# A change to a kernel

A Trainium2 kernel in raw Bass. Each change is traced through the code before it is run; then its result is given, and at the end why.

## The inputs

From the reference program:

~~~python
D_MODEL = 1024
BATCH = 1
SEQ = 256
DEPTH = 2
MEM_LEN = 256
HEAD_DIM = 64
ROPE_THETA = 500000.0
ROPE_DIM = HEAD_DIM // 4
NORM_EPS = 1e-5
POOL_WINDOWS = (2, 4, 8, 16)
POOL_GROUPS = 4
POOL_GROUP_DIM = D_MODEL // 16
POOL_DIM = POOL_GROUPS * POOL_GROUP_DIM
MOBA_HEADS = (D_MODEL - POOL_DIM) // HEAD_DIM
MOBA_DIM = MOBA_HEADS * HEAD_DIM
MOBA_BLOCK = 256
MOBA_TOPK = 3
MOBA_QC = 16
AB_IN = POOL_DIM + 3 * MOBA_DIM
NSA_HEADS = D_MODEL // HEAD_DIM
NSA_GROUPS = 4
NSA_HPG = NSA_HEADS // NSA_GROUPS
NSA_KV_DIM = NSA_GROUPS * HEAD_DIM
CMP_LEN = 32
CMP_STRIDE = 16
CMP_HIDDEN = 4 * HEAD_DIM
SLC_BLOCK = 64
SLC_TOPN = 16
WINDOW = 512
NSA_QC = 32
FORCE_SCORE = 1e4
C_IN = NSA_HEADS * HEAD_DIM + 6 * NSA_KV_DIM + 3 * NSA_HEADS
XA_HEADS = 4
XA_DIM = XA_HEADS * HEAD_DIM
D_FF = 2816
N_EXPERTS = 8
TOP_K = 2
D_FF_EXPERT = 3584
N_EVEN = (DEPTH + 1) // 2
N_ODD = DEPTH // 2
kernel_name = 'hybrid_pool_moba_nsa_moe_decoder'
~~~

The reference program's inputs, by name, type and shape:

~~~text
x: float32 [1, 256, 1024]
mem: float32 [1, 256, 1024]
positions: int32 [256]
norm_g: float32 [2, 3, 1024]
mem_g: float32 [1024]
final_g: float32 [1024]
w_in_ab: float32 [1, 1024, 2560]
pool_w: float32 [1, 4, 64, 64]
pool_scale: float32 [1, 256]
w_out_ab: float32 [1, 1024, 1024]
ffn_w_gate: float32 [1, 1024, 2816]
ffn_w_up: float32 [1, 1024, 2816]
ffn_w_down: float32 [1, 2816, 1024]
w_in_c: float32 [1, 1024, 2608]
cmp_pe_k: float32 [1, 32, 64]
cmp_pe_v: float32 [1, 32, 64]
cmp_k_w1: float32 [1, 2048, 256]
cmp_k_w2: float32 [1, 256, 64]
cmp_v_w1: float32 [1, 2048, 256]
cmp_v_w2: float32 [1, 256, 64]
w_out_c: float32 [1, 1024, 1024]
router_w: float32 [1, 1024, 8]
moe_w_gate: float32 [1, 8, 1024, 3584]
moe_w_up: float32 [1, 8, 1024, 3584]
moe_w_down: float32 [1, 8, 3584, 1024]
xa_wq: float32 [2, 1024, 256]
xa_wkv: float32 [2, 1024, 512]
xa_wo: float32 [2, 256, 1024]
~~~

## The kernel

This version passes the check below. Parts that the changes do not touch are left out, as marked.

~~~python
import math
from contextlib import ExitStack, contextmanager
import numpy as np
import concourse.bass as bass
from concourse import mybir
F32 = mybir.dt.float32
F32R = mybir.dt.float32r
BF16 = mybir.dt.bfloat16
I32 = mybir.dt.int32
U32 = mybir.dt.uint32
ALU = mybir.AluOpType
ACT = mybir.ActivationFunctionType
AX = mybir.AxisListType.X
P = 128
D = 1024
S = 256
TT = S // P
KD = D // P
DH = 64
# ... lines 20 to 29 left out
NCMP = (S - CMP_LEN) // CMP_STRIDE + 1
# ... lines 31 to 36 left out
NE = 8
# ... lines 38 to 42 left out
PARTS = 4
# ... lines 44 to 61 left out
class Tally:
    def __init__(self):
        self.n, self.i, self.per = {}, None, {}
    def value(self, sem):
        n = self.n.get(sem.name, 0)
        per = self.per.get(sem.name, 0)
        return n if self.i is None or not per else self.i * per + n
    def next(self, sem, k=1):
        self.n[sem.name] = self.n.get(sem.name, 0) + k
        return self.value(sem)
    @contextmanager
    def loop(self, eng, start, count, per):
        before = dict(self.n)
# ... lines 75 to 90 left out
def build(nc, x, mem, positions, norm_g, mem_g, final_g, w_in_ab, pool_w, pool_scale, w_out_ab,
# ... lines 92 to 95 left out
    with ctx:
        def sb(name, shape, dt=F32):
            return ctx.enter_context(nc.sbuf_tensor(name, shape, dt))
        def sem(name):
            return ctx.enter_context(nc.semaphore(name))
        ring = sb("ring", [P, RING, SLOT])
        xs = sb("xs", [P, TT, D])
# ... lines 103 to 105 left out
        hT_lo = sb("hT_lo", [P, KD, S], F32R)
        ident = sb("ident", [P, P])
        identb = sb("identb", [P, P], BF16)
        causal = sb("causal", [P, P], BF16)
        cmask = sb("cmask", [P, TT, 4, NCMP])
# ... lines 111 to 120 stand in the diff
        pscale = small[:, 7 * KD:7 * KD + 2]
        pe_kv = small[:, 7 * KD + 2:NROWS].rearrange("p (v j) -> p v j", v=2)
        pw = sb("pw", [P, 2, DH])
        w2 = sb("w2", [P, 2, 2, DH])
        rw = sb("rw", [P, KD, NE])
# ... lines 126 to 138 left out
        rstd = sb("rstd", [P, TT])
# ... lines 140 to 143 left out
        coef = sb("coef", [P, 8])
        sg = sb("sg", [P, TT, 48])
# ... lines 146 to 156 stand in the diff
        most = sb("most", [P, 2])
        rounds = sb("rounds", [P, 1], I32)
# ... lines 159 to 161 left out
        turned_x = ExitStack()
        hT = turned_x.enter_context(nc.sbuf_tensor("hT", [P, KD, S], F32))
# ... lines 164 to 170 stand in the diff
        sc = first_kv[:, 0:480].rearrange("p (t h n) -> p t h n", t=TT, h=16)
        ec = first_kv[:, 480:960].rearrange("p (t h n) -> p t h n", t=TT, h=16)
# ... lines 173 to 187 left out
        moe_g, fin_g = flat_band[:, 0:D], flat_band[:, D:2 * D]
# ... lines 189 to 197 left out
        X = flat_band[:, :].rearrange("p (v f g n j) -> p v f g n j", v=2, f=2, g=GROUPS, n=16)
# ... lines 199 to 215 left out
        x_hi = sb("x_hi", [P, KD, P], F32R)
        x_lo = sb("x_lo", [P, KD, P], F32R)
        a_hi = sb("a_hi", [P, 4, P], F32R)
# ... lines 219 to 224 stand in the diff
        rows_in = h[:, 0, :]
        token_rows = nc.dram_tensor("token_rows", (S, D), F32).ap()
        ps = ctx.enter_context(nc.psum_tensor("ps", [P, 8, 512], F32))
# ... lines 228 to 232 left out
        first_weights = [sem(f"first_weights_{q}") for q in range(PARTS)]
        weights_used = sem("weights_used")
        act_turn_full, act_turn_done = sem("act_turn_full"), sem("act_turn_done")
        dve_turn_full, dve_turn_done = sem("dve_turn_full"), sem("dve_turn_done")
        scores_ready, nmax_ready, probs_ready = sem("scores_ready"), sem("nmax_ready"), sem("probs_ready")
# ... lines 238 to 243 left out
        dve_step, act_step = sem("dve_step"), sem("act_step")
        squared, rms_ready, rstd_ready = sem("squared"), sem("rms_ready"), sem("rstd_ready")
# ... lines 246 to 251 left out
        rT_ready = [sem("rT_ready_act"), sem("rT_ready_dve")]
        h_ready = sem("h_ready")
        angles_ready, tables_ready = sem("angles_ready"), sem("tables_ready")
        gains_loaded = sem("gains_loaded")
# ... lines 256 to 264 left out
        x_hi_ready, x_lo_ready = sem("x_hi_ready"), sem("x_lo_ready")
# ... lines 266 to 268 left out
        f_part_used = sem("f_part_used")
        ffn_added = sem("ffn_added")
# ... lines 271 to 276 stand in the diff
        rows_asked = sem("rows_asked")
        scattered, added = sem("scattered"), sem("added")
# ... lines 279 to 282 left out
        def rows(w, r0, k):
            return w[bass.ds(r0, k * P), :].rearrange("(k p) n -> p k n", p=P)
# ... lines 285 to 297 left out
        FFN_FIRST = len(HEAD_UNITS)
        FFN_LOOP = FFN_FIRST + 1
# ... lines 300 to 305 stand in the diff
            FIRST_ORDER += [("g", s), ("u", s), ("d", s - 1)]
        LOOP_ORDER = FIRST_ORDER[:2] + [("d", LAST)] + FIRST_ORDER[2:]
# ... lines 308 to 311 left out
        FIRST_PARTS = PARTS * len(FIRST_ORDER)
# ... lines 313 to 361 left out
        def _(sp):
# ... lines 363 to 392 left out
            sp.dma_start(xs[:, :, :], x[0].rearrange("(t p) d -> p t d", p=P)).then_inc(x_loaded, 16)
# ... lines 394 to 411 left out
            def ring_free(unit):
                if unit < RING:
                    sp.wait_ge(weights_used, t.value(weights_used) + unit - RING + 2)
                else:
                    sp.wait_ge(lo_ready, t.value(lo_ready) - PARTS * (RING - 1))
# ... lines 417 to 430 left out
            sp.wait_ge(routed, 1)
            n_more = sp.value_load(rounds[0:1, 0:1], min_val=NE - 1, max_val=2 * NE - 1)
# ... lines 433 to 444 left out
        def _(pool):
            steps = [0]
            def step(ins):
                ins.then_inc(pool_step, 1)
                steps[0] += 1
                pool.wait_ge(pool_step, steps[0])
# ... lines 451 to 453 left out
            step(pool.affine_select(out=ident[:, :], in_=zeros[:, 0:P], compare_op=ALU.not_equal, fill=1.0,
                                    base=0, pattern=[[-1, P]], channel_multiplier=1))
# ... lines 456 to 461 left out
            step(pool.affine_select(out=identb[:, :], in_=zeros[:, 0:P], compare_op=ALU.not_equal, fill=1.0,
                                    base=0, pattern=[[-1, P]], channel_multiplier=1))
            step(pool.affine_select(out=causal[:, :], in_=zeros[:, 0:P], compare_op=ALU.is_ge, fill=-BIG,
                                    base=0, pattern=[[-1, P]], channel_multiplier=1))
            for hd in range(4):
                step(pool.affine_select(out=cmask[:, :, hd, :], in_=zeros[:, 0:TT * NCMP].rearrange("p (t n) -> p t n", t=TT),
                                        compare_op=ALU.is_ge, fill=-BIG, base=-(CMP_LEN - 1),
                                        pattern=[[P, TT], [-CMP_STRIDE, NCMP]], channel_multiplier=1))
            step(pool.memset(of_head[:, :], 1.0))
            step(pool.affine_select(out=of_head[:, :], in_=of_head[:, :], compare_op=ALU.is_ge, fill=0.0,
                                    base=0, pattern=[[-NCMP, 8]], channel_multiplier=1))
            step(pool.affine_select(out=of_head[:, :], in_=of_head[:, :], compare_op=ALU.is_ge, fill=0.0,
                                    base=NCMP - 1, pattern=[[NCMP, 8]], channel_multiplier=-1))
# ... lines 475 to 481 stand in the diff
                for tt in range(TT):
                    step(pool.tensor_scalar(band[:, g, tt, 0:16], counts[:, :], 1.0 / w, None, ALU.max))
                step(pool.affine_select(out=band[:, g, :, :], in_=band[:, g, :, :], compare_op=ALU.is_ge, fill=0.0,
                                        base=0, pattern=[[-P, TT], [1, S]], channel_multiplier=-1))
                step(pool.affine_select(out=band[:, g, :, :], in_=band[:, g, :, :], compare_op=ALU.is_ge, fill=0.0,
                                        base=w - 1, pattern=[[P, TT], [-1, S]], channel_multiplier=1))
            for g in range(4):
                for tt in range(TT):
                    step(pool.tensor_tensor(band[:, g, tt, tt * P:(tt + 1) * P], band[:, g, tt, tt * P:(tt + 1) * P],
                                            ident[:, :], ALU.subtract))
            pool.nop().then_inc(consts_ready, 1)
            pool.wait_ge(pv_done, 2 * (MOBA_UNITS + 1 + 2 + 8))
            pool.dma_start(moe_g, norm_g[1, 2].partition_broadcast(P)).then_inc(gains_loaded, 16)
            pool.dma_start(fin_g, final_g.partition_broadcast(P)).then_inc(gains_loaded, 16)
            t = Tally()
            def fetch():
# ... lines 498 to 509 stand in the diff
        def _(pe):
            t = Tally()
            def clear():
                for full, done in ((act_turn_full, act_turn_done), (dve_turn_full, dve_turn_done), (pv_full, pv_done)):
                    if t.value(full):
                        pe.wait_ge(done, t.value(full))
# ... lines 516 to 531 left out
            def turn_half(of, half, stands=None, follows=True):
                if stands is not None:
                    stands()
                if follows:
                    turned_stand()
                clear()
                for j in range(2):
                    for n in range(2):
                        for tt in range(TT):
                            k = 4 * half + 2 * j + n
                            mm = pe.transpose(ps[:, 4 + j, (n * TT + tt) * P:(n * TT + tt + 1) * P],
                                              of[:, tt, k * P:(k + 1) * P], ident[:, :])
                    mm.then_inc(xT_full, 1)
                    t.next(xT_full)
# ... lines 546 to 548 left out
            def x_stands():
# ... lines 550 to 577 left out
            def project(n, fresh=None, needs=None, after={}, between=None):
                each = PART // n if n >= P else KD
                b = [acc(tt) for tt in range(TT)]
                for q, ks in enumerate([range(k, min(k + each, KD)) for k in range(0, KD, each)]):
                    if fresh is not None:
                        pe.wait_ge(hT_lo_ready, fresh + ks[-1] // 2 + 1)
# ... lines 584 to 591 left out
            def turned_q(fresh):
                b = [acc(pr) for pr in range(2)]
                for q in range(2):
# ... lines 595 to 597 left out
                    for k in range(4 * q, 4 * q + 4):
                        if k % 2 == 0:
                            pe.wait_ge(hT_lo_ready, fresh + k // 2 + 1)
# ... lines 601 to 667 left out
            def scores(q_of, k_of, is_causal):
# ... lines 669 to 762 left out
            def pool_weights():
                pe.wait_ge(pooled_ready, 1)
                for pr in range(2):
                    for j in range(2):
                        half = slice(j * DH, (j + 1) * DH)
# ... lines 768 to 806 left out
            fresh = t.value(xT_full)
            project(512, after={1: lambda: turn_half(xs, 0, x_before)})
            cross(0, fresh)
            fresh = t.value(xT_full) - 2
# ... lines 811 to 858 left out
            fresh = t.value(xT_full)
# ... lines 860 to 895 left out
            def compressed():
# ... lines 897 to 906 left out
                mm.then_inc(dve_turn_full, 1)
                t.next(dve_turn_full)
            def cmp_scores():
# ... lines 910 to 917 left out
                mm.then_inc(dve_turn_full, 1)
# ... lines 919 to 949 left out
            pe.wait_ge(dve_turn_done, t.value(dve_turn_full))
# ... lines 951 to 974 left out
            pe.wait_ge(dve_turn_done, k1)
# ... lines 976 to 996 left out
            pe.wait_ge(probs_ready, 2 * scores.k)
# ... lines 998 to 1000 left out
            fresh = t.value(xT_full)
# ... lines 1002 to 1039 stand in the diff
                    mm = pe.matmul(ps[:, 7, S:S + 1], sel[:, tt, :], token[:, tt:tt + 1], start=(tt == 0), stop=(tt == TT - 1))
                mm.then_inc(row_of_full, 1)
            def turn_rows():
                pe.wait_ge(rows_landed, t.next(rows_landed, 16))
                for k in range(KD):
                    mm = pe.transpose(ps[:, 2 + k // 4, (k % 4) * P:(k % 4 + 1) * P], rows_in[:, k * P:(k + 1) * P], ident[:, :])
                mm.then_inc(gathered, 1)
# ... lines 1047 to 1060 left out
            def part(terms, bnks, first_, last):
# ... lines 1062 to 1064 left out
                for (hi, lo, at), bnk in zip(terms, bnks):
                    w_h = w_hi[:, st, at:at + 512]
                    pe.matmul(ps[:, bnk, :], hi, w_h, start=first_ and (bnk != part.open), stop=False, skip_group_check=True)
                    part.open = bnk
                    pe.matmul(ps[:, bnk, :], lo, w_h, start=False, stop=False, skip_group_check=True)
                pe.wait_ge(lo_ready, t.value(lo_ready))
                for (hi, lo, at), bnk in zip(terms, bnks):
                    mm = pe.matmul(ps[:, bnk, :], hi, w_lo[:, st, at:at + 512], start=False, stop=last, skip_group_check=True)
# ... lines 1073 to 1080 stand in the diff
            def e_down(first_, last):
                for q in range(PARTS):
                    part.open = None
                    part([(a_hi[:, q, :], a_lo[:, q, :], c * 512) for c in range(2)], (0, 1), first_ and q == 0,
                         last and q == PARTS - 1)
            def e_turn():
                pe.wait_ge(e_act_ready, t.next(e_act_ready))
                for kc in range(4):
# ... lines 1089 to 1101 stand in the diff
                    if s or not first_:
                        pe.wait_ge(a_hi_ready, t.value(e_turned))
                        pe.wait_ge(a_lo_ready, t.value(e_turned))
                        if s == 1 and not first_:
# ... lines 1106 to 1111 stand in the diff
                            pe.wait_ge(selT_ready, t.value(selT_full))
                        else:
# ... lines 1114 to 1126 stand in the diff
                expert(False)
            pe.wait_ge(a_hi_ready, t.value(e_turned))
# ... lines 1129 to 1136 left out
        def _(sc_):
            t = Tally()
            def step(ins):
                ins.then_inc(act_step, 1)
                sc_.wait_ge(act_step, t.next(act_step))
            def turned_block(dst, n=512, rows_=P, scale=1.0):
                sc_.wait_ge(act_turn_full, t.next(act_turn_full))
                sc_.activation(dst, ps[0:rows_, 4, 0:n], ACT.Copy, scale=scale).then_inc(act_turn_done, 1)
# ... lines 1145 to 1147 left out
            def high(slot, q, width=PART):
# ... lines 1149 to 1151 left out
                sc_.activation(f_w_hi[:, high.k % F_STAGES, 0:width], ring[:, slot % RING, q * PART:q * PART + width],
                               ACT.Copy).then_inc(f_hi_ready, 1)
# ... lines 1154 to 1161 left out
            def turn_half(gain, half):
                for j in range(2):
                    pair_in(gain, 4 * half + 2 * j, 4 + j)
            def squares(c, of=xs, into=ss):
                if c:
                    sc_.wait_ge(squared, t.value(squared))
                for tt in range(TT):
                    half = of[:, tt, c * 512:(c + 1) * 512]
# ... lines 1170 to 1186 left out
            def exps(a, buf, is_causal, between=None, scale=None):
                for tt in range(TT):
# ... lines 1189 to 1193 left out
                    for c in range(4):
                        ins = sc_.activation(pr[:, c, :], ps[:, 2 * tt + c // 2, c % 2 * keys:(c % 2 + 1) * keys], ACT.Exp,
                                             bias=nmax[:, a % 2, 4 * tt + c:4 * tt + c + 1],
                                             scale=1.0 if scale is None else scale[:, tt:tt + 1])
                    ins.then_inc(probs_ready, 1)
# ... lines 1199 to 1202 left out
            def y_high(ks):
                sc_.wait_ge(xT_full, t.next(xT_full))
                sc_.activation(hT_hi[:, ks, :], ps[:, 5, :].rearrange("p (k s) -> p k s", k=2), ACT.Copy).then_inc(hT_hi_ready, 1)
            def k_stands(layer):
                sc_.wait_ge(act_turn_full, t.next(act_turn_full))
                sc_.activation(x_kT[layer], ps[:, 4, :].rearrange("p (j s) -> p j s", j=2), ACT.Copy, scale=SCALE).then_inc(act_turn_done, 1)
            def cross(layer, slot, then=None):
# ... lines 1210 to 1222 left out
                sc_.activation(x_qT[:, 0, :], ps[:, (c - 1) % 2, 0:S], ACT.Copy).then_inc(acc_free[0], 1)
                sc_.activation(first_table[:, :], half_pi[:, :], ACT.Exp)
                high(slot + 1, 1)
                sc_.wait_ge(rstd_ready, t.next(rstd_ready))
# ... lines 1227 to 1348 left out
            def silus(s):
                for tt in range(TT):
                    sc_.activation(sgate[:, tt * FSTEP:(tt + 1) * FSTEP], ps[:, bank_of(s) + tt, 0:FSTEP], ACT.Silu,
                                   scale=rstd[:, tt:tt + 1]).then_inc(silu_ready, 1)
# ... lines 1353 to 1365 left out
            sc_.wait_ge(rstd_ready, t.next(rstd_ready))
# ... lines 1367 to 1459 left out
            for half in range(2):
                sc_.wait_ge(xT_full, t.value(xT_full) + 1)
                t.next(xT_full, 2)
                for n in range(2):
                    k = 4 * half + n
                    ins = sc_.activation(hT[:, k, :], ps[:, 4, n * S:(n + 1) * S], ACT.Copy, scale=gT[:, 5, k:k + 1])
                ins.then_inc(rT_ready[0], 1)
                squares(half)
# ... lines 1468 to 1475 stand in the diff
                        sc_.wait_ge(weights_ready[slot], t.next(weights_ready[slot], 16))
                    n = t.value(hi_ready)
                    if not isinstance(n, int) or n >= STAGES:
                        sc_.wait_ge(part_used, n - STAGES + 1)
                    sc_.activation(w_hi[:, high_e.k % STAGES, :], raw(slot, q), ACT.Copy).then_inc(hi_ready, 1)
# ... lines 1481 to 1483 left out
            def save_x():
                sc_.wait_ge(gathered, t.next(gathered))
                sc_.activation(x_hi[:, :, :].rearrange("p (b a) c -> p b (a c)", b=2), ps[:, 2:4, :], ACT.Copy).then_inc(x_hi_ready, 1)
            def save_down():
                sc_.activation(out_hi[:, :].rearrange("p (c n) -> p c n", c=2), ps[:, 0:2, :], ACT.Copy).then_inc(out_hi_ready, 1)
            def e_save_turned():
                sc_.wait_ge(e_turned, t.next(e_turned))
                sc_.activation(a_hi[:, :, :].rearrange("p a b -> p (a b)"), ps[:, 6, :], ACT.Copy).then_inc(a_hi_ready, 1)
            def expert(slots, first_):
                for s in range(ESTEPS):
# ... lines 1494 to 1496 left out
                    if s == 1 and not first_:
                        sc_.wait_ge(part_used, t.value(hi_ready) - PARTS)
                        save_down()
                    if s == 5:
                        sc_.wait_ge(selT_full, t.next(selT_full))
                        sc_.activation(selT[:, :], ps[:, 7, 0:S], ACT.Copy).then_inc(selT_ready, 1)
                    high_e(slots["u", s])
                    sc_.wait_ge(part_used, t.value(hi_ready) - PARTS)
                    sc_.activation(e_gate[:, :], ps[:, 4, :], ACT.Silu).then_inc(e_silu_ready, 1)
                    if s or not first_:
# ... lines 1507 to 1514 stand in the diff
            high_e(END_SLOT)
            sc_.wait_ge(part_used, t.value(hi_ready))
            save_down()
            for tt in range(TT):
                sc_.wait_ge(last_added, tt + 1)
                sc_.activation(h[:, tt, :], xs[:, tt, :], ACT.Square, scale=D ** -0.5, accum_out=ss[:, 0, tt:tt + 1]).then_inc(squared, 1)
# ... lines 1521 to 1523 left out
        def _(ve):
            t = Tally()
            def step(ins):
                ins.then_inc(dve_step, 1)
                ve.wait_ge(dve_step, t.next(dve_step))
            def turned_block(dst, n=512, scale=None):
                ve.wait_ge(dve_turn_full, t.next(dve_turn_full))
# ... lines 1531 to 1534 left out
                ins.then_inc(dve_turn_done, 1)
            def low(slot, q, width=PART):
# ... lines 1537 to 1540 left out
                ve.tensor_tensor(f_w_lo[:, st, 0:width], ring[:, slot % RING, q * PART:q * PART + width],
                                 f_w_hi[:, st, 0:width].bitcast(F32), ALU.subtract).then_inc(f_lo_ready, 1)
# ... lines 1543 to 1551 left out
            def turn_half(gain, half):
                for j in range(2):
                    pair_in(gain, 4 * half + 2 * j, 4 + j)
            def root(into=rstd):
                ve.wait_ge(rms_ready, t.next(rms_ready))
                ve.reciprocal(into[:, :], rms[:, :]).then_inc(rstd_ready, 1)
                ve.wait_ge(rstd_ready, t.next(rstd_ready))
# ... lines 1559 to 1568 left out
            def add_x(tt, c, full, n):
                part = xs[:, tt, c * 512:(c + 1) * 512]
                ve.tensor_tensor(part, ps[:, acc(tt, full, n), :], part, ALU.add).then_inc(acc_free[tt], 1)
# ... lines 1572 to 1607 left out
            def y_low(ks):
                t.next(xT_full)
                ve.wait_ge(hT_hi_ready, t.next(hT_hi_ready))
                ve.tensor_tensor(hT_lo[:, ks, :], ps[:, 5, :].rearrange("p (k s) -> p k s", k=2),
                                 hT_hi[:, ks, :].bitcast(F32), ALU.subtract).then_inc(hT_lo_ready, 1)
# ... lines 1613 to 1870 left out
            def compressed():
                ve.wait_ge(dve_turn_full, t.next(dve_turn_full))
                for par in range(2):
                    half = slice(par * DH, (par + 1) * DH)
# ... lines 1875 to 1880 left out
                ve.nop().then_inc(dve_turn_done, 1)
                ve.nop().then_inc(cmp_kv_ready, 1)
            def cmp_shift():
                ve.wait_ge(dve_turn_full, t.next(dve_turn_full))
# ... lines 1885 to 1888 left out
                ins.then_inc(dve_turn_done, 1)
                ve.wait_ge(dve_turn_done, t.value(dve_turn_full))
# ... lines 1891 to 1893 left out
                ve.tensor_tensor(flat, flat, cmx[:, 0, :].unsqueeze(2).to_broadcast([P, 32, NCMP]), ALU.subtract).then_inc(cmp_shifted, 1)
            sgv = sg[:, :, :].rearrange("p t (h b) -> p t h b", b=3)
            def cmp_weigh():
# ... lines 1897 to 1903 left out
                ve.tensor_tensor(flat, flat, cmx[:, 3, :].unsqueeze(2).to_broadcast([P, 32, NCMP]), ALU.mult).then_inc(cmp_probs, 1)
# ... lines 1905 to 1971 left out
            for half in range(2):
                ve.wait_ge(xT_full, t.next(xT_full, 2))
                for n in range(2):
                    k = 4 * half + 2 + n
                    ins = ve.tensor_scalar(hT[:, k, :], ps[:, 5, n * S:(n + 1) * S], gT[:, 5, k:k + 1], None, ALU.mult)
                ins.then_inc(rT_ready[1], 1)
                if half == 0:
                    add_x(1, 1, f_part_used, parts)
# ... lines 1980 to 2028 stand in the diff
                    ve.wait_ge(hi_ready, t.next(hi_ready))
                    st = low_e.k % STAGES
                    ve.tensor_tensor(w_lo[:, st, :], raw(slot, q), w_hi[:, st, :].bitcast(F32), ALU.subtract).then_inc(lo_ready, 1)
                    low_e.k += 1
            low_e.k = 0
            def save_x():
                ve.wait_ge(x_hi_ready, t.next(x_hi_ready))
                ve.tensor_tensor(x_lo[:, :, :].rearrange("p (b a) c -> p b (a c)", b=2), ps[:, 2:4, :],
                                 x_hi[:, :, :].rearrange("p (b a) c -> p b (a c)", b=2).bitcast(F32), ALU.subtract).then_inc(x_lo_ready, 1)
            def save_down():
                ve.wait_ge(out_hi_ready, t.next(out_hi_ready))
                ve.tensor_tensor(out_lo[:, :].rearrange("p (c n) -> p c n", c=2), ps[:, 0:2, :],
                                 out_hi[:, :].rearrange("p (c n) -> p c n", c=2).bitcast(F32), ALU.subtract).then_inc(out_lo_ready, 1)
            def e_save_turned():
                ve.wait_ge(a_hi_ready, t.next(a_hi_ready))
                ve.tensor_tensor(a_lo[:, :, :].rearrange("p a b -> p (a b)"), ps[:, 6, :],
                                 a_hi[:, :, :].rearrange("p a b -> p (a b)").bitcast(F32), ALU.subtract).then_inc(a_lo_ready, 1)
            def add_scattered(tt, b, of, done):
                ve.wait_ge(scattered, t.next(scattered))
                part = xs[:, tt, :].rearrange("p (c n) -> p c n", c=2)
# ... lines 2049 to 2054 stand in the diff
                    if s == 1 and not first_:
                        save_down()
                    if s in (3, 4) and not first_:
                        add_scattered(s - 3, 2, bass.ds(it, 1), added)
                    if s == LAST - 1:
                        ve.wait_ge(selT_full, t.next(selT_full))
                        choose(it + 1)
# ... lines 2062 to 2065 left out
                    if s or not first_:
                        low_e(slots["d", s - 1 if s else LAST])
                    ve.wait_ge(part_used, t.value(hi_ready) - (PARTS if s or not first_ else 0))
# ... lines 2069 to 2077 stand in the diff
            e_save_turned()
            low_e(END_SLOT)
# ... lines 2080 to 2085 stand in the diff
                ve.scalar_tensor_tensor(h[:, tt, :], xs[:, tt, :], rstd[:, tt:tt + 1], fin_g[:, :], ALU.mult, ALU.mult).then_inc(out_ready, 1)
_INS = ["x", "mem", "positions", "norm_g", "mem_g", "final_g", "w_in_ab", "pool_w", "pool_scale", "w_out_ab",
# ... lines 2088 to 2104 left out
~~~

## The check

Each version is built for the chip and then run in the instruction-level simulator with its race detector on. The run must end, and the outputs must be finite and agree with the reference within bounds. A version can fail by a data race, a semaphore race, a deadlock, NaN or inf, wrong values, a read of memory that it has not written, or a refusal by the build. The simulator fills memory that was never written with NaN and refuses most reads of bytes that still belong to an earlier tile. The race detector takes semaphore waits and drains, with what follows from them, as order. Queue order serves between TensorE's matmuls and transposes, except in the row-tile case below; on another engine it does not order a compute instruction's write after an earlier compute instruction's read, whatever the distance. It also counts as data races, when nothing orders them, two engines on one PSUM bank and 32-partition quadrant, reads included; two matmuls from different row tiles of one tiling mode into one bank and quadrant; and two Pool instructions in which different Q7 cores both read or both write the same 16 partitions, the cores being counted from each operand's start partition. A wait on an engine's compute instruction covers its earlier compute instructions. Most reads of SBUF or PSUM bytes last written under another tensor's name are refused, padding included.

## Change 1, to the kernel above

~~~diff
--- before.py
+++ after.py
@@ -111,10 +111,11 @@
         of_head = sb("of_head", [P, 8])
         zeros = sb("zeros", [P, 2 * P])
         band = sb("band", [P, 4, TT, S])
-        before = sb("before", [P, P])
-        ones = sb("ones", [P, P])
-        iota128 = sb("iota128", [P, P])
-        iota8 = iota128[:, 0:NE]
+        before = sb("before", [P, P], BF16)
+        ones = sb("ones", [P, P], BF16)
+        iota129 = sb("iota129", [P, P + 1])
+        iota8, iota128 = iota129[:, 0:NE], iota129[:, 1:P + 1]
+        hot = sb("hot", [P, 2, TT, NE])
         NROWS = 7 * KD + 2 + 2 * 16
         small = sb("small", [P, NROWS])
         gT = small[:, 0:7 * KD].rearrange("p (g k) -> p g k", g=7)
@@ -146,11 +147,9 @@
         kcmpT = sb("kcmpT", [P, 2, 2, NCMP])
         hidT = sb("hidT", [P, 2, 2, GROUPS * NCMP])
         cmx = sb("cmx", [P, 4, 32])
-        logit = sb("logit", [P, TT, NE])
         top = sb("top", [P, TT, 8])
         topi = sb("topi", [P, TT, 8], U32)
-        topf = sb("topf", [P, TT, 8])
-        member = sb("member", [P, TT, NE])
+        member = sb("member", [P, TT, NE], BF16)
         gap = sb("gap", [P, 4, TT])
         gate = sb("gate", [P, TT, 3 * NE + 1])
         rank = hidT[:, :, :, :].rearrange("p v k n -> p (v k n)")[:, 0:TT * 3 * NE].rearrange("p (t e) -> p t e", t=TT)
@@ -164,7 +163,6 @@
         turned_x.close()
         hT_hi = early("hT_hi", [P, KD, S], F32R)
         kvm = early("kvm", [P, 2, TT, KV_COLS])
-        hot = kvm[:, 0, 0, 0:2 * TT * NE].rearrange("p (j t e) -> p j t e", j=2, t=TT)
         mem_x = kvm[:, :, :, :].rearrange("p l t c -> p (l t c)")[:, 0:TT * D].rearrange("p (t d) -> p t d", t=TT)
         kvm_v = kvm[:, :, :, 256:KV_COLS].rearrange("p l t (h d) -> p l t h d", d=DV)
         first_kv = kvm[:, 0, :, :].rearrange("p t c -> p (t c)")
@@ -219,6 +217,7 @@
         a_lo = sb("a_lo", [P, 4, P], F32R)
         e_act = sb("e_act", [P, ESTEP])
         e_gate = sb("e_gate", [P, ESTEP])
+        first_sel = e_act[:, 0:TT * P].rearrange("p (t s) -> p t s", t=TT)
         out_hi, out_lo = sb("out_hi", [P, D], F32R), sb("out_lo", [P, D], F32R)
         sel = sb("sel", [P, TT, P])
         selT = sb("selT", [P, S], F32R)
@@ -271,6 +270,9 @@
         out_hi_ready, out_lo_ready = sem("out_hi_ready"), sem("out_lo_ready")
         gap_ready, gap_exp, members_ready, routed = sem("gap_ready"), sem("gap_exp"), sem("members_ready"), sem("routed")
         sel_ready, gathered = sem("sel_ready"), sem("gathered")
+        first_sel_ready, first_full = sem("first_sel_ready"), sem("first_full")
+        first_hi_ready, first_lo_ready = sem("first_hi_ready"), sem("first_lo_ready")
+        totals_full, totals_taken = sem("totals_full"), sem("totals_taken")
         selT_full, selT_ready = sem("selT_full"), sem("selT_ready")
         rows_stored, row_of_full, row_of_ready, rows_landed = (sem("rows_stored"), sem("row_of_full"), sem("row_of_ready"),
                                                                sem("rows_landed"))
@@ -300,6 +302,7 @@
         FFN_LAST = FFN_LOOP + 4
         MID_FIRST = FFN_LAST + 1
         MOE_FIRST = MID_FIRST + len(MID_UNITS)
+        FIRST_BANKS = (2, 3, 0, 1)
         LAST = ESTEPS - 1
         FIRST_ORDER = [("g", 0), ("u", 0)]
         for s in range(1, ESTEPS):
@@ -475,7 +478,7 @@
             step(pool.memset(v_heads[:, :, :, DH:DV], 1.0))
             step(pool.affine_select(out=before[:, :], in_=zeros[:, 0:P], compare_op=ALU.is_ge, fill=1.0,
                                     base=0, pattern=[[-1, P]], channel_multiplier=1))
-            step(pool.iota(iota128[:, :], [[1, P]], base=0, channel_multiplier=0, allow_small_or_imprecise_dtypes=True))
+            step(pool.iota(iota129[:, :], [[1, P + 1]], base=0, channel_multiplier=0, allow_small_or_imprecise_dtypes=True))
             step(pool.iota(token[:, :], [[P, TT]], base=0, channel_multiplier=1, allow_small_or_imprecise_dtypes=True))
             pool.wait_ge(counts_ready, 1)
             for g, w in enumerate(WINDOWS):
@@ -498,12 +501,16 @@
                 pool.wait_ge(row_of_ready, t.next(row_of_ready))
                 pool.sem_inc(rows_asked, 1)
                 pool.indirect_dma_start(rows_in, None, token_rows[:, :], bass.IndirectOffsetOnAxis(ap=row_of[:, 0:1], axis=0)).then_inc(rows_landed, 16)
-            pool.wait_ge(h_ready, 1)
+            pool.wait_ge(gains_loaded, 16 * 2)
+            pool.wait_ge(rstd_ready, 7)
+            for tt in range(TT):
+                step(pool.tensor_scalar(h[:, tt, :], xs[:, tt, :], rstd[:, tt:tt + 1], None, ALU.mult))
+                step(pool.tensor_tensor(h[:, tt, :], h[:, tt, :], moe_g[:, :], ALU.mult))
             pool.dma_start(token_rows.rearrange("(t p) d -> p t d", p=P), h[:, :, :]).then_inc(rows_stored, 16)
             pool.wait_ge(rows_stored, 16)
+            fetch()
             pool.wait_ge(routed, 1)
             n_more = pool.value_load(rounds[0:1, 0:1], min_val=NE - 1, max_val=2 * NE - 1)
-            fetch()
             with t.loop(pool, 0, n_more, {row_of_ready: 1}) as it:
                 fetch()
         @block.tensor
@@ -1002,38 +1009,39 @@
             project(512, after={1: lambda: turn_half(xs, 0, x_before)})
             cross(1, fresh)
             b = 6
-            for half in range(2):
-                if half:
-                    turn_half(xs, 1, x_stands, False)
-                for j in range(2):
-                    pe.wait_ge(rT_ready[j], half + 1)
-                for tt in range(TT):
-                    for k in range(4 * half, 4 * half + 4):
+            def logits(k0):
+                for tt in range(TT):
+                    for k in (k0, k0 + 1):
                         mm = pe.matmul(ps[:, b, tt * NE:(tt + 1) * NE], hT[:, k, tt * P:(tt + 1) * P], rw[:, k, :],
                                        start=(tt == k == 0), stop=(k == KD - 1), skip_group_check=True)
                         if tt == k == 0:
                             mm.then_inc(weights_used, 1)
-            mm.then_inc(dve_turn_full, 1)
+                return mm
+            pe.wait_ge(rT_ready[0], 1)
+            logits(0)
+            pe.wait_ge(rT_ready[1], 1)
+            turn_half(xs, 1, x_stands, False)
+            logits(2)
+            pe.wait_ge(rT_ready[0], 2)
+            logits(4)
+            pe.wait_ge(rT_ready[1], 2)
+            logits(6).then_inc(dve_turn_full, 1)
             t.next(dve_turn_full)
             pe.wait_ge(members_ready, t.next(members_ready))
-            pe.wait_ge(dve_turn_done, t.value(dve_turn_full))
+            b = 7
             pe.matmul(ps[:, b, 0:NE], before[:, :], member[:, 0, :], start=True, stop=True)
             pe.matmul(ps[:, b, NE:2 * NE], ones[:, :], member[:, 0, :], start=True, stop=False)
-            pe.matmul(ps[:, b, NE:2 * NE], before[:, :], member[:, 1, :], start=False, stop=True)
-            pe.matmul(ps[:, b, 2 * NE:3 * NE], ones[:, :], member[:, 0, :], start=True, stop=False)
-            pe.matmul(ps[:, b, 2 * NE:3 * NE], ones[:, :], member[:, 1, :], start=False, stop=True).then_inc(dve_turn_full, 1)
+            pe.matmul(ps[:, b, NE:2 * NE], before[:, :], member[:, 1, :], start=False, stop=True).then_inc(dve_turn_full, 1)
             t.next(dve_turn_full)
-            clear()
-            pe.wait_ge(probs_ready, 2 * scores.k)
-            pe.wait_ge(h_ready, 1)
-            def gather():
-                pe.wait_ge(sel_ready, t.next(sel_ready))
-                for k in range(KD):
-                    for tt in range(TT):
-                        mm = pe.matmul(ps[:, 2 + k // 4, (k % 4) * P:(k % 4 + 1) * P], h[:, tt, k * P:(k + 1) * P],
-                                       sel[:, tt, :], start=(tt == 0), stop=(tt == TT - 1))
-                mm.then_inc(gathered, 1)
-                t.next(gathered)
+            pe.matmul(ps[:, 6, 0:NE], ones[:, :], member[:, 0, :], start=True, stop=False)
+            pe.matmul(ps[:, 6, 0:NE], ones[:, :], member[:, 1, :], start=False, stop=True).then_inc(totals_full, 1)
+            pe.wait_ge(first_sel_ready, 1)
+            for k in range(KD):
+                for tt in range(TT):
+                    mm = pe.matmul(ps[:, FIRST_BANKS[k // 2], (k % 2) * P:(k % 2 + 1) * P], xs[:, tt, k * P:(k + 1) * P],
+                                   first_sel[:, tt, :], start=(tt == 0), stop=(tt == TT - 1))
+                if k % 2:
+                    mm.then_inc(first_full, 1)
             def find_rows():
                 pe.wait_ge(sel_ready, t.next(sel_ready))
                 for tt in range(TT):
@@ -1073,8 +1081,10 @@
                 mm.then_inc(part_used, 1)
                 t.next(part_used)
             part.k = 0
-            def e_wide(bnk):
+            def e_wide(bnk, fresh=False):
                 for q in range(PARTS):
+                    if fresh:
+                        pe.wait_ge(first_lo_ready, q + 1)
                     part.open = None
                     part([(x_hi[:, 2 * q + n, :], x_lo[:, 2 * q + n, :], n * 512) for n in range(2)], (bnk, bnk),
                          q == 0, q == PARTS - 1)
@@ -1089,13 +1099,12 @@
                     mm = pe.transpose(ps[:, 6, kc * P:(kc + 1) * P], e_act[:, kc * P:(kc + 1) * P], ident[:, :])
                 mm.then_inc(e_turned, 1)
                 t.next(e_turned)
-            pe.wait_ge(routed, 1)
-            n_more = pe.value_load(rounds[0:1, 0:1], min_val=NE - 1, max_val=2 * NE - 1)
             def expert(first_):
-                pe.wait_ge(x_hi_ready, t.value(gathered))
-                pe.wait_ge(x_lo_ready, t.value(gathered))
+                if not first_:
+                    pe.wait_ge(x_hi_ready, t.value(gathered))
+                    pe.wait_ge(x_lo_ready, t.value(gathered))
                 for s in range(ESTEPS):
-                    e_wide(4)
+                    e_wide(4, first_ and s == 0)
                     e_wide(5)
                     if s == LAST:
                         turn_rows()
@@ -1106,6 +1115,8 @@
                             pe.wait_ge(out_hi_ready, t.next(out_hi_ready))
                             pe.wait_ge(out_lo_ready, t.next(out_lo_ready))
                         e_down(s == 1, s == 0)
+                    if s == 0 and first_:
+                        pe.wait_ge(totals_taken, 1)
                     e_turn()
                     if s in (2, 3) and not first_:
                         if s == 2:
@@ -1114,13 +1125,16 @@
                             pe.wait_ge(added, t.next(added))
                         scatter(s - 2, 2)
                     if s == 4:
+                        if first_:
+                            pe.wait_ge(sel_ready, t.next(sel_ready))
                         turn_sel()
                     if s == LAST - 1:
                         find_rows()
                     if s == LAST - 1 and not first_:
                         pe.wait_ge(added, t.next(added))
-            gather()
             expert(True)
+            pe.wait_ge(routed, 1)
+            n_more = pe.value_load(rounds[0:1, 0:1], min_val=NE - 1, max_val=2 * NE - 1)
             with t.loop(pe, 0, n_more, {lo_ready: NPARTS, part_used: NPARTS, e_act_ready: ESTEPS, e_turned: ESTEPS,
                                       sel_ready: 1, rows_landed: 16, gathered: 1, scattered: 2, added: 2, selT_full: 1,
                                       out_hi_ready: 1, out_lo_ready: 1}) as it:
@@ -1468,8 +1482,6 @@
             root()
             sc_.wait_ge(gap_ready, t.next(gap_ready))
             sc_.activation(gap[:, 1, :], gap[:, 0, :], ACT.Exp).then_inc(gap_exp, 1)
-            sc_.wait_ge(routed, 1)
-            n_more = sc_.value_load(rounds[0:1, 0:1], min_val=NE - 1, max_val=2 * NE - 1)
             def high_e(slot):
                 for q in range(PARTS):
                     if q == 0:
@@ -1507,8 +1519,14 @@
                         high_e(slots["d", s - 1 if s else LAST])
                 save_x()
             t.n.update({w.name: trunk_loads[w.name] for w in weights_ready})
-            save_x()
+            for q in range(PARTS):
+                sc_.wait_ge(first_full, q + 1)
+                for k in (2 * q, 2 * q + 1):
+                    ins = sc_.activation(x_hi[:, k, :], ps[:, FIRST_BANKS[q], (k % 2) * P:(k % 2 + 1) * P], ACT.Copy, scale=gT[:, 5, k:k + 1])
+                ins.then_inc(first_hi_ready, 1)
             expert(FIRST_SLOTS, True)
+            sc_.wait_ge(routed, 1)
+            n_more = sc_.value_load(rounds[0:1, 0:1], min_val=NE - 1, max_val=2 * NE - 1)
             with t.loop(sc_, 0, n_more, {**SLOT_LOADS, hi_ready: NPARTS, e_turned: ESTEPS, selT_full: 1, gathered: 1}) as it:
                 expert(LOOP_SLOTS, False)
             e_save_turned()
@@ -1980,49 +1998,45 @@
             root()
             ve.wait_ge(dve_turn_full, t.next(dve_turn_full))
             for tt in range(TT):
-                ins = ve.tensor_scalar(logit[:, tt, :], ps[:, 6, tt * NE:(tt + 1) * NE], rstd[:, tt:tt + 1], None, ALU.mult)
-            ins.then_inc(dve_turn_done, 1)
-            ve.wait_ge(dve_turn_done, t.value(dve_turn_full))
+                ins = ve.max(top[:, tt, :], ps[:, 6, tt * NE:(tt + 1) * NE])
+            step(ins)
             for tt in range(TT):
-                step(ve.max(top[:, tt, :], logit[:, tt, :]))
-                step(ve.max_index(topi[:, tt, :], top[:, tt, :], logit[:, tt, :]))
-            ve.tensor_tensor(gap[:, 0, :], top[:, :, 1], top[:, :, 0], ALU.subtract).then_inc(gap_ready, 1)
-            step(ve.tensor_copy(topf[:, :, :], topi[:, :, :]))
-            for j in range(2):
-                for tt in range(TT):
-                    ins = ve.tensor_scalar(hot[:, j, tt, :], iota8, topf[:, tt, j:j + 1], None, ALU.is_equal)
+                ins = ve.max_index(topi[:, tt, :], top[:, tt, :], ps[:, 6, tt * NE:(tt + 1) * NE])
             step(ins)
+            step(ve.tensor_tensor(hot[:, :, :, :], iota8.unsqueeze(1).unsqueeze(1).to_broadcast([P, 2, TT, NE]),
+                                  topi[:, :, 0:2].rearrange("p t j -> p j t").unsqueeze(3).to_broadcast([P, 2, TT, NE]), ALU.is_equal))
             ve.tensor_tensor(member[:, :, :], hot[:, 0], hot[:, 1], ALU.add).then_inc(members_ready, 1)
-            ve.wait_ge(gains_loaded, 16 * 2)
+            step(ve.tensor_tensor(gap[:, 0, :], top[:, :, 1], top[:, :, 0], ALU.subtract))
+            ve.tensor_tensor(gap[:, 0, :], gap[:, 0, :], rstd[:, :], ALU.mult).then_inc(gap_ready, 1)
+            ve.wait_ge(dve_turn_full, t.next(dve_turn_full))
+            step(ve.scalar_tensor_tensor(rank[:, :, 0:NE], ps[:, 7, 0:TT * NE].rearrange("p (t e) -> p t e", t=TT), 1.0,
+                                         member[:, :, :], ALU.add, ALU.mult))
             for tt in range(TT):
-                ins = ve.scalar_tensor_tensor(h[:, tt, :], xs[:, tt, :], rstd[:, tt:tt + 1], moe_g[:, :], ALU.mult, ALU.mult)
-            ins.then_inc(h_ready, 1)
-            ve.wait_ge(gap_exp, 1)
-            step(ve.tensor_scalar(gap[:, 2, :], gap[:, 1, :], 1.0, None, ALU.add))
-            step(ve.reciprocal(gap[:, 2, :], gap[:, 2, :]))
-            step(ve.tensor_tensor(gap[:, 3, :], gap[:, 1, :], gap[:, 2, :], ALU.mult))
-            for tt in range(TT):
-                step(ve.tensor_scalar(gate[:, tt, 1:NE + 1], hot[:, 0, tt, :], gap[:, 2, tt:tt + 1], None, ALU.mult))
-                step(ve.scalar_tensor_tensor(gate[:, tt, 1:NE + 1], hot[:, 1, tt, :], gap[:, 3, tt:tt + 1], gate[:, tt, 1:NE + 1],
-                                             ALU.mult, ALU.add))
-            ve.wait_ge(dve_turn_full, t.next(dve_turn_full))
-            for tt in range(TT):
-                step(ve.scalar_tensor_tensor(rank[:, tt, 0:NE], ps[:, 6, tt * NE:(tt + 1) * NE], 1.0, member[:, tt, :],
-                                             ALU.add, ALU.mult))
-            step(ve.tensor_scalar(rank[:, :, 0:NE], rank[:, :, 0:NE], -1.0, None, ALU.add))
-            ve.tensor_reduce(most[:, 0:1], ps[:, 6, 2 * NE:3 * NE], AX, ALU.max).then_inc(dve_turn_done, 1)
-            ve.wait_ge(dve_turn_done, t.value(dve_turn_full))
-            for j in range(1, 3):
-                step(ve.tensor_scalar(rank[:, :, j * NE:(j + 1) * NE], rank[:, :, 0:NE], -float(P * j), None, ALU.add))
-                step(ve.tensor_copy(gate[:, :, j * NE + 1:(j + 1) * NE + 1], gate[:, :, 1:NE + 1]))
-            step(ve.tensor_scalar(most[:, 1:2], most[:, 0:1], P + 0.5, float(NE), ALU.is_gt, ALU.mult))
-            step(ve.tensor_scalar(most[:, 1:2], most[:, 1:2], float(NE - 1), None, ALU.add))
-            ve.tensor_copy(rounds[:, :], most[:, 1:2]).then_inc(routed, 1)
-            ve.wait_ge(routed, 1)
-            n_more = ve.value_load(rounds[0:1, 0:1], min_val=NE - 1, max_val=2 * NE - 1)
+                ins = ve.tensor_scalar(first_sel[:, tt, :], iota128, rank[:, tt, 0:1], rstd[:, tt:tt + 1], ALU.is_equal, ALU.mult)
+            ins.then_inc(first_sel_ready, 1)
+            ve.wait_ge(totals_full, 1)
+            ve.tensor_reduce(most[:, 0:1], ps[:, 6, 0:NE], AX, ALU.max).then_inc(totals_taken, 1)
+            ve.wait_ge(totals_taken, 1)
+            def rest_of_routing():
+                for j in range(1, 3):
+                    step(ve.tensor_scalar(rank[:, :, j * NE:(j + 1) * NE], rank[:, :, 0:NE], -float(P * j), None, ALU.add))
+                ve.wait_ge(gap_exp, 1)
+                step(ve.tensor_scalar(gap[:, 2, :], gap[:, 1, :], 1.0, None, ALU.add))
+                step(ve.reciprocal(gap[:, 2, :], gap[:, 2, :]))
+                step(ve.tensor_tensor(gap[:, 3, :], gap[:, 1, :], gap[:, 2, :], ALU.mult))
+                for tt in range(TT):
+                    step(ve.tensor_scalar(gate[:, tt, 1:NE + 1], hot[:, 0, tt, :], gap[:, 2, tt:tt + 1], None, ALU.mult))
+                    step(ve.scalar_tensor_tensor(gate[:, tt, 1:NE + 1], hot[:, 1, tt, :], gap[:, 3, tt:tt + 1], gate[:, tt, 1:NE + 1],
+                                                 ALU.mult, ALU.add))
+                for j in range(1, 3):
+                    step(ve.tensor_copy(gate[:, :, j * NE + 1:(j + 1) * NE + 1], gate[:, :, 1:NE + 1]))
+                step(ve.tensor_scalar(most[:, 1:2], most[:, 0:1], P + 0.5, float(NE), ALU.is_gt, ALU.mult))
+                step(ve.tensor_scalar(most[:, 1:2], most[:, 1:2], float(NE - 1), None, ALU.add))
+                ve.tensor_copy(rounds[:, :], most[:, 1:2]).then_inc(routed, 1)
+                ve.wait_ge(routed, 1)
             def choose(it):
                 for tt in range(TT):
-                    ins = ve.tensor_scalar(sel[:, tt, :], iota128[:, :], rank[:, tt, bass.ds(it, 1)], None, ALU.is_equal)
+                    ins = ve.tensor_scalar(sel[:, tt, :], iota128, rank[:, tt, bass.ds(it, 1)], None, ALU.is_equal)
                 ins.then_inc(sel_ready, 1)
             def low_e(slot):
                 for q in range(PARTS):
@@ -2049,6 +2063,9 @@
                 ve.scalar_tensor_tensor(part, ps[:, b:b + 2, :], gate[:, tt, of], part, ALU.mult, ALU.add).then_inc(done, 1)
             def expert(slots, first_, it):
                 for s in range(ESTEPS):
+                    if first_ and s == 2:
+                        choose(0)
+                        rest_of_routing()
                     low_e(slots["g", s])
                     if s or not first_:
                         e_save_turned()
@@ -2069,9 +2086,14 @@
                     ve.wait_ge(e_silu_ready, t.next(e_silu_ready))
                     ve.tensor_tensor(e_act[:, :], ps[:, 5, :], e_gate[:, :], ALU.mult).then_inc(e_act_ready, 1)
                 save_x()
-            choose(0)
-            save_x()
+            for q in range(PARTS):
+                ve.wait_ge(first_hi_ready, q + 1)
+                for k in (2 * q, 2 * q + 1):
+                    ins = ve.scalar_tensor_tensor(x_lo[:, k, :], ps[:, FIRST_BANKS[q], (k % 2) * P:(k % 2 + 1) * P], gT[:, 5, k:k + 1],
+                                                  x_hi[:, k, :].bitcast(F32), ALU.mult, ALU.subtract)
+                ins.then_inc(first_lo_ready, 1)
             expert(FIRST_SLOTS, True, 0)
+            n_more = ve.value_load(rounds[0:1, 0:1], min_val=NE - 1, max_val=2 * NE - 1)
             with t.loop(ve, 0, n_more, {hi_ready: NPARTS, e_silu_ready: ESTEPS, a_hi_ready: ESTEPS, x_hi_ready: 1,
                                       scattered: 2, selT_full: 1, row_of_full: 1, out_hi_ready: 1}) as it:
                 expert(LOOP_SLOTS, False, it + 1)
@@ -2080,6 +2102,7 @@
             save_down()
             for tt in range(TT):
                 add_scattered(tt, 2 + 2 * tt, slice(NE, NE + 1), last_added)
+            ve.wait_ge(gains_loaded, 16 * 2)
             for tt in range(TT):
                 ve.wait_ge(rms_ready, t.next(rms_ready))
                 step(ve.reciprocal(rstd[:, tt:tt + 1], rms[:, tt:tt + 1]))
~~~

### Trace

1. Hunks in order.
- Buffers: `before`, `ones` and `member` become BF16. `iota128` becomes `iota129` with views `iota8` and `iota128`. `hot` gets its own [P,2,TT,NE] tensor. `logit` and `topf` go. `first_sel` is a view of `e_act`.
- Six new semaphores, and `FIRST_BANKS = (2, 3, 0, 1)`.
- Pool: 129-wide iota; Pool computes `h` itself; `fetch()` moves ahead of the `routed` wait.
- PE: logits in k pairs; ranks in bank 7, totals in bank 6; the first gather reads `xs` and `first_sel`; `clear()` and the waits on `dve_turn_done`, `probs_ready` and `h_ready` go; `value_load` moves after `expert(True)`.
- ACT: the first `x_hi` is copied per bank with a gain; `value_load` moves.
- DVE: top-k reads PSUM; ranks count from 1; the rest of routing moves into step s=2; the first `x_lo` is formed per bank; a `gains_loaded` wait is added at the end.

2. Space. `before` and `ones` give back 256 bytes each, `logit` and `topf` 64 each, `member` 32; `hot` takes 128 and the iota 4 more. Net shrinkage.

3. Are the iota views consistent? `[[1, P + 1]]` with base 0 gives 0..128. `iota8` is 0..7, matching `topi`. `iota128` is 1..128. Fill of `before` is 1 where p < j, so the matmul counts earlier members. `(count + 1) * member` gives 1.. for members and 0 for others. Members 1..128 match slots; 0 matches none. For j=1, rank 129 becomes 1 and a non-member becomes -128. The removed `-1` is matched by the shift.

4. Logits. `logits(0)` waits `rT_ready[0]` at 1, and k=0,1 are the two that ACT writes for half 0. k=2,3 come from DVE, awaited by `rT_ready[1]` at 1. Both waits stand before `turn_half(xs, 1, x_stands, False)`, which rewrites banks 4 and 5, so the old halves have been read. k=4,5 and 6,7 wait the second counts. `start` is true only at tt=k=0, so columns 8:16 find cleared bits and overwrite at k=0, then add.

5. Can DVE use raw logits? rstd is positive and constant per token, so the order holds; `gap` is multiplied by `rstd` later, after a `step`. `ve.max` and `ve.max_index` each read eight fp32 values in bank 6. The Trainium skill's PSUM page allows VectorE PSUM reads at element alignment, and here `top` is in SBUF. The step after the two `max` instructions covers both. The `hot` operands are fp32 and uint32 with three free dims; the DVE operand page says streams are converted to fp32, and 0..7 is exact.

6. Bank 6 and 7 reuse without `dve_turn_done`. Rank matmuls write bank 7 after `members_ready`. That increment is on DVE after its reads of bank 6, and the earlier `step` waits order those reads. DVE also passed `root()`, which waits `rms_ready` from ACT, so earlier ACT reads of PSUM are ordered too, including the exponentials. This replaces `clear()` and the `probs_ready` wait for banks 0 to 3. In bank 7 the second `start=True` clears bits, not data, so columns 0:8 keep their sums; columns 8:16 accumulate from matmul two to three. Totals go to bank 6 while DVE reads bank 7: separate banks. `e_turn` rewrites bank 6 at s=0 only after `totals_taken`. No later printed PE line calls `clear()`, so the missing `dve_turn_done` increments strand nobody in the printed code.

7. BF16 matmuls: `before` and `ones` stationary, `member` moving, all BF16 with 0/1 values, PSUM fp32. The memset of `ones` is in a left-out line; any other reader of `ones` is not shown.

8. First gather. `first_sel` is one-hot times rstd with two fp32 pointer scalars. Lhs [token, feature], rhs [token, slot], output [feature, slot]. k=0,1 fill bank 2, then first_full=1; k=6,7 fill bank 1, then first_full=4. ACT reads bank q after q+1, DVE after `first_hi_ready` q+1; ACT is then on the next bank. PE writes none of those again before `first_lo_ready` reaches 4 in `e_wide(4, True)`. `e_down` in banks 0 and 1 comes at s=1, `turn_rows` in banks 2 and 3 at s=6. No shared bank at once.

9. Does `e_act` overwrite `first_sel` too early? DVE writes `e_act` at s=0 after waiting `first_hi_ready` 4, hence ACT's `first_full` 4, hence PE's reads. Same tensor, so no name trouble.

10. Gain: `x_hi` is the rounded product with `gT[:, 5, k]`; `x_lo` is the same product less `x_hi`, written as F32R. `moe_g` is `norm_g[1, 2]`, row 5. Consistent with fetched rows.

11. Counts of `gathered`. The old `gather()` made it 1; now the first comes from `turn_rows` at s=6 in `expert(True)`. ACT `save_x` waits 1, x_hi_ready becomes 1, DVE follows, and PE's loop waits `t.value(gathered)`. The tally line after `turn_rows` is left out, but the loop table carries `gathered: 1`. The initial `x_hi` no longer uses these semaphores.

12. Pool's `h`. `rstd_ready` 7: six norm rows and one memory norm match the seven rows of `gT`; the root calls are partly left out. The seventh root follows ACT's squares, so `xs` and any scratch use of `h` are settled. `moe_g` is awaited by `gains_loaded` 32. Each write is followed by a `step` before the in-place multiply and the DMA. Later writes of `xs` and `rstd`: DVE's `add_scattered` waits `scattered`, which follows PE's `rows_landed` wait, which follows Pool's steps. `rows_in` overwrites `h` after `rows_stored` 16.

13. Deadlock over `routed`? DVE increments it at s=2. ACT, PE and DVE read `rounds` after the first expert. Pool's `fetch()` waits `row_of_ready` in that expert, needing no `routed`. SP waits `routed` before its loop; the first-expert loads stand in left-out lines, and the printed structure puts them before `n_more`. PE waits `sel_ready` 1 at s=4, after `choose(0)` at s=2; the next, at s=5, meets `choose(1)`, which waits `selT_full`. `gap_exp` was raised by ACT before its expert. No cycle.

14. `gate` is finished at s=2 of the first expert and first read in the loop. `most` is read after `totals_taken`. `fin_g` is awaited at the end.

15. Weighing. No printed line fails. The riskiest new access is Pool's own write of `h` from `xs` and `rstd`, closed by `pool.wait_ge(rstd_ready, 7)` as far as seven roots can be counted; next is the reuse of banks 0 to 3 and 7 without `clear()`, closed by `members_ready` behind `root()`. Residual doubt lies in unseen lines: the root count, SP's loads, other readers of `ones`. The forecast is a pass.

Verdict before the run: it passes the check (chance of passing: 77 in 100).

### Result

The version passed the check. It also gave the right result on a Trainium2 chip.

## Why change 1 passed

A near version failed with a data race:

~~~text
PsumBankConflict: PSUM bank conflict (core 0): DVE READ(ps) and the earlier PE WRITE(ps) both use PSUM bank 7, partitions 0-31, and nothing orders them: the earlier instruction is PE instruction #2658 and engine DVE is only synchronized with PE instructions through #2656.
Prior Instruction I-3386 :  PE Matmult out=[dt.float32@ps_set+3600:[[4096, 128], [1, 8]]] in=[dt.bfloat16@member_set+8:[[16, 128], [1, 8]], dt.bfloat16@ones_set:[[128, 128], [1, 128]]] start_tensor_calc=False stop_tensor_calc=True tile_size=(128, 128) tile_position=(0, 0)  update:S[totals_full]++1
[cut]
~~~

From that version to this one:

~~~diff
--- before.py
+++ after.py
@@ -303,4 +303,5 @@
         MID_FIRST = FFN_LAST + 1
         MOE_FIRST = MID_FIRST + len(MID_UNITS)
+        FIRST_BANKS = (2, 3, 0, 1)
         LAST = ESTEPS - 1
         FIRST_ORDER = [("g", 0), ("u", 0)]
@@ -1033,10 +1034,10 @@
             pe.matmul(ps[:, b, NE:2 * NE], before[:, :], member[:, 1, :], start=False, stop=True).then_inc(dve_turn_full, 1)
             t.next(dve_turn_full)
-            pe.matmul(ps[:, b, 2 * NE:3 * NE], ones[:, :], member[:, 0, :], start=True, stop=False)
-            pe.matmul(ps[:, b, 2 * NE:3 * NE], ones[:, :], member[:, 1, :], start=False, stop=True).then_inc(totals_full, 1)
+            pe.matmul(ps[:, 6, 0:NE], ones[:, :], member[:, 0, :], start=True, stop=False)
+            pe.matmul(ps[:, 6, 0:NE], ones[:, :], member[:, 1, :], start=False, stop=True).then_inc(totals_full, 1)
             pe.wait_ge(first_sel_ready, 1)
             for k in range(KD):
                 for tt in range(TT):
-                    mm = pe.matmul(ps[:, 2 + k // 4, (k % 4) * P:(k % 4 + 1) * P], xs[:, tt, k * P:(k + 1) * P],
+                    mm = pe.matmul(ps[:, FIRST_BANKS[k // 2], (k % 2) * P:(k % 2 + 1) * P], xs[:, tt, k * P:(k + 1) * P],
                                    first_sel[:, tt, :], start=(tt == 0), stop=(tt == TT - 1))
                 if k % 2:
@@ -1115,4 +1116,6 @@
                             pe.wait_ge(out_lo_ready, t.next(out_lo_ready))
                         e_down(s == 1, s == 0)
+                    if s == 0 and first_:
+                        pe.wait_ge(totals_taken, 1)
                     e_turn()
                     if s in (2, 3) and not first_:
@@ -1125,5 +1128,4 @@
                         if first_:
                             pe.wait_ge(sel_ready, t.next(sel_ready))
-                            pe.wait_ge(totals_taken, 1)
                         turn_sel()
                     if s == LAST - 1:
@@ -1521,5 +1523,5 @@
                 sc_.wait_ge(first_full, q + 1)
                 for k in (2 * q, 2 * q + 1):
-                    ins = sc_.activation(x_hi[:, k, :], ps[:, 2 + k // 4, (k % 4) * P:(k % 4 + 1) * P], ACT.Copy, scale=gT[:, 5, k:k + 1])
+                    ins = sc_.activation(x_hi[:, k, :], ps[:, FIRST_BANKS[q], (k % 2) * P:(k % 2 + 1) * P], ACT.Copy, scale=gT[:, 5, k:k + 1])
                 ins.then_inc(first_hi_ready, 1)
             expert(FIRST_SLOTS, True)
@@ -2014,5 +2016,5 @@
             ins.then_inc(first_sel_ready, 1)
             ve.wait_ge(totals_full, 1)
-            ve.tensor_reduce(most[:, 0:1], ps[:, 7, 2 * NE:3 * NE], AX, ALU.max).then_inc(totals_taken, 1)
+            ve.tensor_reduce(most[:, 0:1], ps[:, 6, 0:NE], AX, ALU.max).then_inc(totals_taken, 1)
             ve.wait_ge(totals_taken, 1)
             def rest_of_routing():
@@ -2088,5 +2090,5 @@
                 ve.wait_ge(first_hi_ready, q + 1)
                 for k in (2 * q, 2 * q + 1):
-                    ins = ve.scalar_tensor_tensor(x_lo[:, k, :], ps[:, 2 + k // 4, (k % 4) * P:(k % 4 + 1) * P], gT[:, 5, k:k + 1],
+                    ins = ve.scalar_tensor_tensor(x_lo[:, k, :], ps[:, FIRST_BANKS[q], (k % 2) * P:(k % 2 + 1) * P], gT[:, 5, k:k + 1],
                                                   x_hi[:, k, :].bitcast(F32), ALU.mult, ALU.subtract)
                 ins.then_inc(first_lo_ready, 1)
~~~

The easiest place to break is bank 7 just after the rank matmuls. The third of them raises `dve_turn_full`. DVE then reads `ps[:, 7, 0:TT * NE]` while PE goes straight on to the totals. The line that keeps this right is `pe.matmul(ps[:, 6, 0:NE], ones[:, :], member[:, 0, :], start=True, stop=False)`, which sends the totals to bank 6. DVE's top-k reads of bank 6 finished before `members_ready`, and PE waits for that.

The near version wrote the totals to `ps[:, b, 2 * NE:3 * NE]` with `b = 7`. Its message fits exactly: offset 3600 is 7 × 512 + 16, the operand is `member_set+8`, and the update is `totals_full`, so this is the second totals matmul, #2658. DVE was ordered only through #2656, the rank matmul carrying `dve_turn_full`. The printed part of the message does not name the DVE instruction, but between DVE's waits on `dve_turn_full` and `totals_full` the only read of `ps` is the `rank` instruction. The check's rule decides: two engines on one bank and quadrant, reads included. The PSUM page calls it a hardware error.

Two more lines belong here. The wait on `totals_taken` moved ahead of `e_turn()`, which writes bank 6. `FIRST_BANKS` gives each pair its own bank; with `2 + k // 4`, ACT could read bank 2 while PE wrote k=2 (the near version has this form, but its printed message does not report that pair).

The trace in hindsight. The forecast was right. Step 6 decided it: "Totals go to bank 6 while DVE reads bank 7: separate banks", together with the `totals_taken` wait before `e_turn`. Step 8 closed the other bank risk by running pairs 0 to 3 through banks 2, 3, 0 and 1. Step 15 ranked Pool's write of `h` as riskiest and the banks second; the near run points to the banks. Among the steps resting on left-out lines or a guess: 7 (the fill of `ones`), 11 (the tally after `turn_rows`), 12 (seven roots, matched to the rows of `gT`) and 13 (SP's first loads). The pass shows that none of these stopped the run or spoiled the checked outputs; it does not print the root count itself.

To carry over. When a change lets PE continue past an increment that releases a reader on another engine, check that PE's next matmuls target another PSUM bank than the one being read, even at disjoint columns, and that the next writer of the new bank waits for its reader.
